# A change to a kernel

A Trainium2 kernel in Tile. Each change is traced through the code before it is run; then its result is given, and at the end why.

## The inputs

From the reference program:

~~~python
D_MODEL = 1024
BATCH = 1
SEQ = 512
DEPTH = 1
CHUNK = 64
D_MIX = 2 * D_MODEL
SSD_WIDTH = D_MIX // 2
SSD_HEAD_DIM = 64
SSD_HEADS = SSD_WIDTH // SSD_HEAD_DIM
SSD_GROUPS = 2
SSD_HPG = SSD_HEADS // SSD_GROUPS
SSD_STATE = 128
SSD_CONV = 4
SSD_CONV_CH = SSD_WIDTH + 2 * SSD_GROUPS * SSD_STATE
SC_WIDTH = D_MIX - SSD_WIDTH
SC_GROUP_DIM = 64
SC_GROUPS = SC_WIDTH // SC_GROUP_DIM
SC_CONV = 3
IN_COLS = SSD_WIDTH + SSD_CONV_CH + SSD_HEADS + 3 * SC_WIDTH
N_EXPERT_GROUPS = 4
EXPERTS_PER_GROUP = 8
N_EXPERTS = N_EXPERT_GROUPS * EXPERTS_PER_GROUP
TOP_K_IN_GROUP = 2
D_FF_EXPERT = D_MODEL // 2
EXPERT_BLOCK = 128
EPS = 1e-6
GRID_W = 64
CTX_LEN = 256
ATT_HEADS = 16
ATT_KV_HEADS = 4
ATT_HEAD_DIM = 64
ATT_GROUP = ATT_HEADS // ATT_KV_HEADS
WINDOW = 128
ATT_BLOCK = 128
ROPE_BASE = 10000.0
ATT_SCALE = ATT_HEAD_DIM ** -0.5
ML_HEADS = 4
ML_QK_DIM = 128
ML_V_DIM = 256
ML_CHUNK = 128
D_FF = 2816
CONV_W = 3
NEG_INF = -1e30
ATT_Q_W = ATT_HEADS * ATT_HEAD_DIM
def setup_inputs(seed=0):
    out = dict(first_inputs(seed))
    for name, value in second_inputs(seed + 1).items():
        if name != "x":
            out[name + "_2"] = value
    return out
def setup_inputs(seed=0):
    import zlib
    import numpy as np
    out = dict(_drawn_inputs(seed))
    spreads = {}
    factors = {'ssd_conv_b': 3.81,
     'ssd_norm': 2.984,
     'final_norm': 2.77,
     'ctx_2': 3.579,
     'b_mod_2': 2.816,
     'norm1_w_2': 8.0,
     'q_norm_w_2': 8.0,
     'k_norm_w_2': 8.0,
     'attn_sink_2': 8.0,
     'ml_norm_w_2': 49.777,
     'norm2_w_2': 8.0,
     'conv_b_2': 8.0}
    for name, (base, spread) in spreads.items():
        noise = np.random.default_rng([zlib.crc32(name.encode()), seed]).standard_normal(out[name].shape)
        drawn = base * np.exp(spread * noise) if base else spread * noise
        out[name] = jnp.asarray(drawn.astype(out[name].dtype))
    for name, factor in factors.items():
        out[name] = (out[name] * factor).astype(out[name].dtype)
    return out
~~~

## The kernel

This version passes the check below. Parts that the changes do not touch are left out, as marked.

~~~python
from collections import deque
from contextlib import ExitStack
from itertools import chain, cycle, islice
import numpy as np
import concourse.bass as bass
import concourse.tile as tile
from concourse import mybir
from concourse.bass import ds
from concourse._compat import with_exitstack
F32 = mybir.dt.float32
F32R = mybir.dt.float32r
BF16 = mybir.dt.bfloat16
# ... lines 13 to 16 left out
PSUM = bass.MemoryType.PSUM
DRAM = bass.MemoryType.DRAM
EPS = 1e-6
P = 128
T = 512
D = 1024
NT = 4
KD = 8
def _cols(v):
    return np.ascontiguousarray(np.asarray(v, np.float32).reshape(-1, P).T)
class Pack:
    def __init__(self):
        self.at = {}
        self.n = 0
    def add(self, name, n):
        self.at[name] = (self.n, n)
        self.n += n
    def __getitem__(self, name):
        o, n = self.at[name]
        return slice(o, o + n)
# ... lines 37 to 45 left out
for _n, _w in (("ident", 128), ("tri", 128), ("ones", 128), ("hid", 16), ("gsum", 32),
# ... lines 47 to 51 left out
ROWS = 36
# ... lines 53 to 55 left out
CL = 256
NSLOT = 64
def host_consts():
    c = np.zeros((P, CS.n), np.float32)
    c[:, CS["ident"]] = np.eye(P)
# ... lines 61 to 92 left out
    def tile(self, shape, dt, tag="", name=None, **kw):
        if tag in self.rows:
            return self.rows[tag][0:shape[0], 0:shape[1]]
        return self.pool.tile(shape, dt, tag=tag, name=name, **kw)
class K:
    def __init__(self, ctx, tc, a, stop=None, start=None):
        self.ctx, self.tc, self.nc, self.a, self.stop, self.start = ctx, tc, tc.nc, a, stop, start
    def split(self, hi, lo, src, eng=None):
        nc = self.nc
        nc.scalar.activation(hi, src, AF.Copy)
# ... lines 103 to 120 left out
    def transpose_split(self, src, tt, hi, lo, nk=KD, pool=None):
        nc = self.nc
        pool, tag = pool or (self.aux, "ax")
        for g in range(nk // 4):
            ps = pool.tile([P, 4, P], F32, tag=tag, name="tps")
            for j in range(4):
                k = g * 4 + j
                nc.tensor.transpose(ps[:, j, :], src[:, k * P:(k + 1) * P], self.ident)
            h = hi[:, g * 4:g * 4 + 4, tt * P:(tt + 1) * P]
            nc.scalar.activation(h, ps, AF.Copy)
# ... lines 131 to 137 left out
    def pool(self, name, bufs=1, side="right"):
# ... lines 139 to 148 left out
    def dense(self, parts, mode, evac, cols=512, nt=NT, tick=None, eng=None):
# ... lines 150 to 152 left out
        ps = [self.mm.tile([P, 512], F32, tag="mm", name=f"mm{i}") for i in range(nb)]
# ... lines 154 to 183 left out
    def run(self):
        self.setup()
        if self.start == "C":
# ... lines 187 to 194 left out
            self.ctx_keys(None)
# ... lines 196 to 202 left out
        else:
            self.phase_a()
            if self.stop == "A":
                self.dump_x()
                self.aux.release()
                self.mm.release()
# ... lines 209 to 213 left out
            if self.stop == "B":
                self.dump_x()
                self.aux.release()
                self.mm.release()
                self.kvp.release()
                self.ringa.release()
                self.xpool.release()
                return
        self.phase_c()
    def setup(self):
        nc, tc, a, ctx = self.nc, self.tc, self.a, self.ctx
        self.const = ctx.enter_context(tc.tile_pool(name="const", bufs=1, side="left"))
        self.ring = ctx.enter_context(tc.tile_pool(name="ring", bufs=3, side="left"))
        self.dram = ctx.enter_context(tc.tile_pool(name="dram", bufs=1, space=DRAM))
        self.mm = self.psum("mm", 4)
        self.aux = self.psum("aux", 4)
        self.mst = self.const.tile([P, 8, 257], F32, name="ml_state")
        self.mcf = self.const.tile([ROWS, 1], F32, name="ml_m")
        self.xpool = self.pool("xp", side="left")
        self.x = self.xpool.tile([P, NT, D], F32, name="x_res")
        self.pv = self.const.tile([P, PV.n], F32, name="pv")
        nc.scalar.dma_start(self.pv, a["pv"])
        for t in range(NT):
            nc.sync.dma_start(self.x[:, t, :], a["x"][0, t * P:(t + 1) * P, :])
        self.ringa = self.pool("ringa", bufs=2, side="left")
        self.set_rings([(self.ring, 3), (self.ringa, 2)])
        self.wide = self.pool("wide")
        self.cst = self.const.tile([P, CS.n], F32, name="cst")
        nc.scalar.dma_start(self.cst, a["cst"])
        self.ident = self.cst[:, CS["ident"]]
        self.tri = self.cst[:, CS["tri"]]
        self.ones = self.cst[:, CS["ones"]]
        self.rw = self.const.tile([P, RW.n], F32, name="rw")
        nc.scalar.dma_start(self.rw, bass.AP(tensor=a["rw"].tensor, offset=a["rw"].offset,
                                             ap=[[0, P], [1, RW.n]]))
        self.mhalf = self.const.tile([P, 8], F32, name="mhalf")
        nc.vector.memset(self.mhalf, -0.5)
        self.rsel = self.const.tile([GR, ROWS], F32R, name="rsel")
        nc.vector.tensor_copy(self.rsel, self.cst[0:GR, CS["rsel"]])
        self.mod = self.dram.tile([2, 6 * D], F32, name="mod")
        self.xd = self.dram.tile([T, D], F32, name="x_spill")
        self.ad = self.dram.tile([2, P, 8, T], F32R, name="att_spill")
        self.yd = self.dram.tile([P, 8, T], F32, name="y_spill")
        self.mod_at = 0
    def mod_steps(self, n):
        for _ in range(n):
            if self.mod_at < 24:
                self.mod_step(self.mod_at)
                self.mod_at += 1
    def mod_step(self, i):
        nc, a = self.nc, self.a
        wm, bm = a["w_mod_2"][0], a["b_mod_2"]
        g, k = divmod(i, KD)
        if i == 0:
            mp = self.const
            cc = self.pv[:, PV["cc"]]
            th = mp.tile([P, 16], F32, name="cth")
            nc.scalar.activation(th, cc, AF.Tanh, scale=0.5)
            sc = mp.tile([P, 16], F32, name="csilu")
            nc.vector.scalar_tensor_tensor(sc, th, 1.0, cc, op0=ALU.add, op1=ALU.mult)
            self.cw = mp.tile([P, KD, 2, 16], F32, name="cw")
            nc.vector.tensor_scalar(self.cw.rearrange("p k r m -> p (k r) m"),
                                    sc[:, :, None].to_broadcast([P, 16, 16]), 0.5, None, op0=ALU.mult)
        if k == 0:
            self.mod_bt = self.bt_pool.tile([P, 512], F32, tag="bt", name="bt")
            for j in range(4):
                o = g * 2048 + j * 512
                nc.scalar.dma_start(self.mod_bt[32 * j:32 * j + 32, :],
                                    bass.AP(tensor=bm.tensor, offset=bm.offset + o, ap=[[0, 32], [1, 512]]))
            self.mod_ps = self.aux.tile([P, 512], F32, tag="ax", name="pmod")
        ps = self.mod_ps
        w = self.load_w(wm[P * k:P * k + P, g * 2048:g * 2048 + 2048], 1, 2048)
        for j in range(4):
            nc.tensor.matmul(ps[32 * j:32 * j + 32, :], self.cw[:, k].rearrange("p r m -> p (r m)"),
                             w[:, 0, j * 512:j * 512 + 512], start=(k == 0), stop=(k == 7),
                             skip_group_check=True)
        if k == KD - 1:
            mt = self.mod_bt
            nc.vector.tensor_add(mt, ps, mt)
            for j in range(4):
# ... lines 294 to 300 stand in the diff
        cx = self.pool("ctxp", side="left")
        self.bt_pool = cx
        bp = self.pool("b_act")
        rt = self.pool("b_rt")
# ... lines 305 to 311 stand in the diff
        self.wsp.release()
        wk = self.pool("b_wk", bufs=1)
        ringl = self.pool("ringl", bufs=2, side="left")
        self.set_rings([(ringm, 2), (self.ring, 3), (self.ringa, 2), (ringl, 2)])
        self.loads = self.expert_loads()
        self.ahead = deque()
        self.prefetch(9)
        gp = self.pool("b_gates")
        rows = RowTiles(gp, self.mst[:, 2:8], ("gic", "gfc", "gna", "gl1", "lp_sg", "lp_qg"))
        gates = chain(self.ctx_keys_norm(rows), self.ctx_gates(rows))
        def one():
            next(gates, None)
        def over():
            for _ in gates:
                pass
            gp.release()
            self.prefetch(9)
            op = self.pool("ovfl")
            self.overflow(op, wk)
            op.release()
            self.ringr = self.pool("ringr", bufs=1)
            self.add_ring(self.ringr)
        def norms():
            self.fn = self.mst[:, 2:8].rearrange("p a b -> p (a b)")[:, 0:D]
            fn = a["final_norm"]
            nc.scalar.dma_start(self.fn, bass.AP(tensor=fn.tensor, offset=fn.offset, ap=[[0, P], [1, D]]))
            self.mod_cols(wk)
        self.experts(bp, wk, ({**{i: one for i in range(1, 8)}, 11: norms}, {8: over}))
        self.ringr.release()
        ringl.release()
        ringm.release()
        wk.release()
        bp.release()
        self.wide.release()
        self.set_rings([(self.ring, 3), (self.ringa, 2)])
    def prefetch(self, n):
        self.ahead.extend(self.load_w(src) for src in islice(self.loads, n))
    def expert_w(self):
        if not self.ahead:
            self.prefetch(1)
        return self.ahead.popleft()
    def expert_loads(self):
        a = self.a
        wg, wu, wd = a["w_gate"][0], a["w_up"][0], a["w_down"][0]
        for e0 in range(0, 32, 2):
            for src in (wg, wu):
                for h in range(2):
                    for i in range(2):
                        yield src[e0 + i][h * 512:h * 512 + 512]
            for dh in range(2):
                for i in range(2):
                    yield wd[e0 + i][:, dh * 512:dh * 512 + 512]
    def kvc_alloc(self):
        self.kvp = self.pool("kvc", side="left")
        self.kc = [self.kvp.tile([P, 4, CL], F32R, name=f"kc{i}") for i in range(2)]
        self.vc = self.kvp.tile([P, 2, 256], F32, name="vc")
        self.hc = [self.kvp.tile([P, KD, CL], F32R, name=f"hcT{i}") for i in range(2)]
        self.ck = self.mst[:, 0:2, 0:256]
        self.cew = self.kvp.tile([P, 2, 8], F32, name="c_ew")
        self.cbc = self.kvp.tile([P, 8, 4], F32, name="c_bc")
    def route(self, bp, rt):
        nc, tc, a = self.nc, self.tc, self.a
        E = 32
        iota = self.cst[:, CS["iota"]]
        riota = self.cst[:, CS["riota"]]
        g, wr = self.route_in
        tris = rt.tile([P, P], BF16, name="tris", bufs=1)
        nc.vector.tensor_sub(tris, self.tri, self.ident)
        oneb = rt.tile([P, P], BF16, name="oneb", bufs=1)
        nc.vector.tensor_copy(oneb, self.ones)
# ... lines 382 to 387 stand in the diff
            hn = hns[t // 2][:, t % 2, :]
            ss = self.xss[:, 0, t:t + 1]
            nc.vector.tensor_add(ss, ss, self.xss[:, 1, t:t + 1])
            last[0] = self.inv_rms(ss, ss, 1.0 / D)
            last[1] = nc.vector.scalar_tensor_tensor(hn, self.x[:, t, :], ss, g, op0=ALU.mult, op1=ALU.mult)
            return hn
        def logits(t, hn):
            hT = hTs[:, :, t % 2 * P:t % 2 * P + P]
            for q in range(2):
                ps = self.aux.tile([P, 4, P], F32, tag="ax", name="tps")
                for j in range(4):
                    k = q * 4 + j
                    nc.tensor.transpose(ps[:, j, :], hn[:, k * P:(k + 1) * P], self.ident)
                if q == 0:
# ... lines 402 to 411 stand in the diff
        for t in range(NT):
            logits(t, hn[t])
# ... lines 414 to 426 stand in the diff
            p = bp if tag in ("posm", "ov", "gsel") else rt
            return p.tile([P] + shape, F32, tag="r_" + tag, name=tag, bufs=1)
        def first_max(v, n, tag):
            m = new([NT, 1], tag + "m")
            nc.vector.tensor_reduce(m, v, op=ALU.max, axis=AX.X)
            eq = new([NT, n], tag + "q")
            nc.vector.tensor_tensor(eq, v, m.to_broadcast([P, NT, n]), op=ALU.is_equal)
            nc.vector.tensor_mul(eq, eq, riota[:, None, :n].to_broadcast([P, NT, n]))
            i = new([NT, 1], tag + "i")
            nc.vector.tensor_reduce(i, eq, op=ALU.max, axis=AX.X)
            nc.vector.tensor_tensor(eq, riota[:, None, :n].to_broadcast([P, NT, n]),
                                    i.to_broadcast([P, NT, n]), op=ALU.is_equal)
            return m, i, eq
        gm, gi, goh = first_max(gl, 4, "g")
        ge = new([NT, 4], "ge")
        nc.vector.tensor_sub(ge, gl, gm.to_broadcast([P, NT, 4]))
        nc.scalar.activation(ge, ge, AF.Exp)
        gw = new([NT, 1], "gw")
        nc.vector.tensor_reduce(gw, ge, op=ALU.add, axis=AX.X)
        es = new([NT, 8], "es")
        em = new([NT, 4, 8], "em")
        nc.vector.tensor_mul(em, el, goh[:, :, :, None].to_broadcast([P, NT, 4, 8]))
        nc.vector.tensor_reduce(es, em.rearrange("p t g e -> p t e g"), op=ALU.add, axis=AX.X)
        m1, i1, oh1 = first_max(es, 8, "e1")
        nc.vector.scalar_tensor_tensor(es, oh1, -3.0e38, es, op0=ALU.mult, op1=ALU.add)
        m2, i2, oh2 = first_max(es, 8, "e2")
        d = new([NT, 1], "d")
        nc.vector.tensor_sub(d, m2, m1)
        nc.scalar.activation(d, d, AF.Exp)
        den = new([NT, 1], "den")
        nc.vector.scalar_tensor_tensor(den, d, 1.0, gw, op0=ALU.add, op1=ALU.mult)
        self.gate = new([NT, 2], "gate")
        nc.vector.reciprocal(self.gate[:, :, 0:1], den)
        nc.vector.tensor_mul(self.gate[:, :, 1:2], self.gate[:, :, 0:1], d)
        sel2 = new([2, NT, 4, 8], "sel2")
        for j, oh in enumerate((oh1, oh2)):
            nc.vector.tensor_mul(sel2[:, j], goh[:, :, :, None].to_broadcast([P, NT, 4, 8]),
                                 oh[:, :, None, :].to_broadcast([P, NT, 4, 8]))
        sel2 = sel2.rearrange("p j t g e -> p j t (g e)")
        sel = new([NT, E], "sel")
        nc.vector.tensor_add(sel, sel2[:, 0], sel2[:, 1])
        selb = rt.tile([P, NT, E], BF16, name="selb", bufs=1)
        nc.vector.tensor_copy(selb, sel)
        pp = self.aux.tile([P, NT + 1, E], F32, tag="ax", name="ppos")
        for t in range(NT + 1):
            for u in range(min(t + 1, NT)):
                nc.tensor.matmul(pp[:, t, :], tris if u == t else oneb, selb[:, u, :], start=(u == 0),
                                 stop=(u == min(t, NT - 1)))
        pos = new([NT + 1, E], "pos")
        nc.vector.tensor_copy(pos, pp)
        cnt = pos[:, NT, :]
        posm = new([NT, E], "posm")
        nc.vector.scalar_tensor_tensor(posm, pos[:, 0:NT, :], 1.0, sel, op0=ALU.add, op1=ALU.mult)
        nc.vector.tensor_scalar(posm, posm, -1.0, None, op0=ALU.add)
        self.posm = posm
        nb = new([E], "nb")
        nc.vector.tensor_scalar(nb, cnt, float(NSLOT), None, op0=ALU.is_gt)
        for k in range(2, T // NSLOT):
            nc.vector.scalar_tensor_tensor(nb, cnt, float(NSLOT * k), nb, op0=ALU.is_gt, op1=ALU.add)
        ov = new([2, E], "ov")
        src = nb
        for i, s in enumerate((1, 2, 4, 8, 16)):
            dst = new([E], f"cs{i}")
            nc.vector.tensor_copy(dst[:, 0:s], src[:, 0:s])
            nc.vector.tensor_add(dst[:, s:], src[:, s:], src[:, :E - s])
            src = dst
        nc.vector.tensor_copy(ov[:, 1], src)
        nc.vector.tensor_sub(ov[:, 0], src, nb)
        self.ov = ov
        self.nov = bp.tile([1, 1], I32, name="nov")
        nc.vector.tensor_copy(self.nov, src[0:1, E - 1:E])
        gs = new([NT, E], "gsel")
        g2 = new([NT, E], "g2")
        nc.vector.tensor_mul(gs, sel2[:, 0], self.gate[:, :, 0:1].to_broadcast([P, NT, E]))
        nc.vector.tensor_mul(g2, sel2[:, 1], self.gate[:, :, 1:2].to_broadcast([P, NT, E]))
        nc.vector.tensor_add(gs, gs, g2)
        self.gsel = gs
        self.gshl = bp.tile([P, NT, E, 2], F32R, name="gshl")
        nc.vector.tensor_copy(self.gshl[:, :, :, 0], gs)
        nc.vector.tensor_sub(self.gshl[:, :, :, 1], gs, self.gshl[:, :, :, 0].bitcast(F32))
    def overflow(self, op, wk):
        nc, tc, a = self.nc, self.tc, self.a
        E, S = 32, NSLOT
# ... lines 510 to 513 left out
        with tc.If(nov > 0), tc.For_i(0, nov, 1) as b:
# ... lines 515 to 535 left out
            pt = new([NT, E], "pt")
            pb = new([NT, 2], "pb")
            ib = i1[:, None, :].to_broadcast([P, NT, E])
            nc.vector.scalar_tensor_tensor(pt, self.posm, 1.0, ib, op0=ALU.add, op1=ALU.mult)
            nc.vector.tensor_reduce(pb[:, :, 0:1], pt, op=ALU.add, axis=AX.X)
            nc.vector.tensor_scalar(pb[:, :, 0:1], pb[:, :, 0:1], r[:, 1:2], None, op0=ALU.add)
            nc.vector.tensor_mul(pt, self.gsel, ib)
            nc.vector.tensor_reduce(pb[:, :, 1:2], pt, op=ALU.add, axis=AX.X)
# ... lines 544 to 551 left out
            for wsrc in (wg, wu):
                ps = self.mm.tile([P, 512], F32, tag="mm", name="opgu")
# ... lines 554 to 562 left out
            hT = self.ffn_mid(wk, pgu[0], pgu[1], S)
            py = [self.mm.tile([P, 512], F32, tag="mm", name=f"opy{i}") for i in range(2)]
            for f in range(4):
# ... lines 566 to 568 left out
                for dh in range(2):
                    nc.tensor.matmul(py[dh][0:S, :], hT[:, f, 0:S], w[:, dh, :], start=(f == 0),
# ... lines 571 to 574 left out
            pt2 = self.aux.tile([P, NT, P], F32, tag="ax", name="oST")
            for t in range(NT):
                nc.tensor.transpose(pt2[0:S, t, :], Sg[:, t, :], self.ident)
            ST = new([NT, P], "oST")[0:S]
            nc.vector.tensor_copy(ST, pt2[0:S])
            for t in range(NT):
                for dh in range(2):
                    dc = slice(dh * 512, dh * 512 + 512)
                    po = self.mm.tile([P, 512], F32, tag="mm", name="opo")
# ... lines 584 to 586 left out
    def ffn_mid(self, wk, pg, pu, np_):
# ... lines 588 to 593 left out
        pt = self.aux.tile([P, 4, P], F32, tag="ax", name="phT")
        for f in range(4):
            nc.tensor.transpose(pt[:, f, :np_], sg[:np_, f * P:(f + 1) * P], self.ident[:np_, :np_])
        hT = wk.tile([P, 4, P], F32, tag="hT", name="hT", bufs=2)
        nc.scalar.activation(hT[:, :, :np_], pt[:, :, :np_], AF.Copy)
        return hT
    def gather(self, xg, S, n):
        nc = self.nc
        for q in range(KD // 2):
            px = self.aux.tile([P, 2, n], F32, tag="ax", name="pxg")
# ... lines 604 to 609 left out
            nc.scalar.activation(xg[:, 2 * q:2 * q + 2, :], px, AF.Copy)
# ... lines 611 to 618 left out
    def take_back(self, wk, S, ST, grp):
        nc = self.nc
        gs = wk.tile([P, 2], F32, tag="gs", name="gs")
        for pr in range(2):
            sc = slice(pr * P, pr * P + P)
            pt = self.aux.tile([P, NT, P], F32, tag="ax", name="pST")
            for t in range(NT):
                nc.tensor.transpose(pt[:, t, :], S[:, t, sc].bitcast(F32), self.ident)
            nc.scalar.activation(ST[:, pr, :], pt.rearrange("p t c -> p (t c)"), AF.Copy)
            pg = self.aux.tile([P, 4], F32, tag="ax", name="pgs")
# ... lines 629 to 637 left out
    def experts(self, bp, wk, extra):
        nc = self.nc
        SST = self.wide.tile([P, 2 * D], F32R, tag="cva", name="SST")
        S = SST[:, 0:D].rearrange("p (t c) -> p t c", t=NT)
        ST = SST[:, D:2 * D].rearrange("p (r c) -> p r c", r=2)
        xg = self.wide.tile([P, KD, 4 * NSLOT], F32, tag="u", name="xg")
        for grp in range(8):
            self.dispatch(S, xg, grp)
            for pr in range(2):
# ... lines 647 to 650 left out
                for _ in range(2):
                    ps = self.mm.tile([P, 512], F32, tag="mm", name="pgu")
# ... lines 653 to 656 left out
                    for k in range(KD):
                        for i in range(2):
                            c = (pr * 2 + i) * NSLOT
                            nc.tensor.matmul(ps[64 * i:64 * i + 64, :], xg[:, k, c:c + NSLOT],
                                             ws[i][k // 4][:, k % 4, :], start=(k == 0), stop=(k == KD - 1),
                                             skip_group_check=True)
# ... lines 663 to 665 left out
                hT = self.ffn_mid(wk, pgu[0], pgu[1], P)
                if 2 * grp + pr in extra[0]:
                    extra[0][2 * grp + pr]()
                for dh in range(2):
                    dc = slice(dh * 512, dh * 512 + 512)
                    ws = [self.expert_w() for i in range(2)]
                    py = self.mm.tile([P, 512], F32, tag="mm", name="pyd")
                    for f in range(4):
                        for i in range(2):
                            nc.tensor.matmul(py[64 * i:64 * i + 64, :], hT[:, f, 64 * i:64 * i + 64],
                                             ws[i][:, f, :], start=(f == 0), stop=(f == 3),
                                             skip_group_check=True)
                    g1 = gs[:, pr:pr + 1]
                    nc.scalar.activation(yh[:, dc], py, AF.Copy, scale=g1)
                    nc.vector.scalar_tensor_tensor(yl[:, dc], py, g1, yh[:, dc].bitcast(F32),
                                                   op0=ALU.mult, op1=ALU.subtract)
                for t in range(NT):
                    for dh in range(2):
                        dc = slice(dh * 512, dh * 512 + 512)
                        po = self.aux.tile([P, 512], F32, tag="ax", name="pcomb")
# ... lines 686 to 705 left out
    def phase_a_body(self, act, wk):
# ... lines 707 to 749 left out
        psd = self.aux.tile([P, T], F32, tag="ax", name="psd")
# ... lines 751 to 766 left out
        for half in range(2):
            u = self.wide.tile([P, 4, T], F32, tag="u", name="u")
            cv = self.wide.tile([P, 4, T], F32, tag=("cva", "cvb")[half], name="cv")
            def ev_c(i, ps):
                nc.scalar.activation(u[:, i, :], ps, AF.Copy)
# ... lines 772 to 778 left out
            stat = self.aux.tile([P, T], F32, tag="ax", name="stat")
# ... lines 780 to 801 left out
            for i in range(4):
                pb = self.aux.tile([P, T], F32, tag="ax", name="pb")
# ... lines 804 to 812 left out
        for g in range(2):
            pz = self.aux.tile([P, T], F32, tag="ax", name="pz")
# ... lines 815 to 841 left out
        for dh in range(2):
# ... lines 843 to 847 left out
            dcol = slice(dh * 512, dh * 512 + 512)
# ... lines 849 to 873 left out
    def headnorm_rope(self, wk, src, nh, rope, t):
# ... lines 875 to 882 left out
        for h in range(2):
            a, b = slice(32 * h, 32 * h + 32), slice(32 - 32 * h, 64 - 32 * h)
# ... lines 885 to 890 left out
    def k_stack(self, wk, kr, dst, cols, bufs=1):
        nc = self.nc
        for pr in range(2):
# ... lines 894 to 896 left out
            nc.scalar.activation(ks[:, :, 0], src, AF.Copy)
            nc.vector.tensor_sub(ks[:, :, 1], src, ks[:, :, 0].bitcast(F32))
            pt = self.aux.tile([P, 2, 2, P], F32, tag="ax", name="pks")
            for h in range(2):
                for j in range(2):
                    nc.tensor.transpose(pt[:, h, j, :],
                                        ks[:, h, j].rearrange("p r d -> p (r d)").bitcast(F32), self.ident)
            for j in range(2):
                nc.scalar.activation(dst[j][:, 2 * pr:2 * pr + 2, cols], pt[:, :, j, :], AF.Copy)
    def gate_rows(self, wk, rp, hi, lo, n, tag, tags=("gwp", "gwh", "gwl")):
# ... lines 907 to 910 left out
        ps = self.aux.tile([P, 512], F32, tag="ax", name="pgr")
        for k0 in range(0, KD, 4):
            ks = slice(k0, k0 + 4)
# ... lines 914 to 937 left out
    def ml_rows(self, rp, gi, gf, n, init, tag):
# ... lines 939 to 945 left out
        for d in range(2):
            r = slice(32 * d, 32 * d + 4)
            def v(ap):
                return ap[:, ::-1] if d else ap
            for c in range(n // P):
                cs = slice(c * P, c * P + P)
# ... lines 952 to 961 left out
    def ml_prev(self, rp, mo, nc_, init, tag):
# ... lines 963 to 965 left out
        f, g = slice(0, 4), slice(32, 36)
# ... lines 967 to 977 left out
    def u_cols(self, rp, u, n, tag):
        nc = self.nc
        k = n // P
        pt = self.aux.tile([P, k, ROWS], F32, tag="ax", name="pu")
        for c in range(k):
            nc.tensor.transpose(pt[:, c, :], u[:, c * P:c * P + P], self.ident[0:ROWS, 0:ROWS])
        uc = rp.tile([P, k, ROWS], F32, tag="uc" + tag, name="uc")
        nc.vector.tensor_copy(uc, pt)
# ... lines 986 to 990 left out
    def mod_cols(self, pool):
# ... lines 992 to 997 left out
        ps = self.aux.tile([P, 32], F32, tag="ax", name="pmc")
        nc.tensor.transpose(ps, rows, self.ident[0:32, 0:32])
# ... lines 1000 to 1003 left out
    def norm_mod(self, pool, src, i, t, hi, lo):
# ... lines 1005 to 1011 left out
        nc.scalar.activation(hn, src, AF.Copy, scale=r)
        yield
        y = pool.tile([P, KD, P], F32, tag="y", name="y", bufs=2)
        tc = slice(t * P, t * P + P)
        for g in range(2):
            ps = self.aux.tile([P, 4, P], F32, tag="ax", name="tps")
            for j in range(4):
                k = 4 * g + j
                nc.tensor.transpose(ps[:, j, :], hn[:, k * P:(k + 1) * P], self.ident)
# ... lines 1021 to 1026 left out
            gs = slice(4 * g, 4 * g + 4)
            self.split(hi[:, gs, tc], lo[:, gs, tc], y[:, gs, :])
    def ctx_norm(self):
# ... lines 1030 to 1049 left out
        g, wr = rin[:, 0:D], rin[:, D:D + KD * 36].rearrange("p (k c) -> p k c", k=KD)
        nf = a["norm_ffn"]
        nc.sync.dma_start(g, bass.AP(tensor=nf.tensor, offset=nf.offset, ap=[[0, P], [1, D]]))
        nc.sync.dma_start(wr, a["wr"].rearrange("(k p) c -> p k c", p=P))
        self.route_in = g, wr
    def ctx_transpose(self):
        for t in range(2):
            self.transpose_split(self.hcn[:, t, :], t, self.hc[0], self.hc[1], pool=(self.mm, "mm"))
# ... lines 1058 to 1060 left out
    def ctx_keys(self, tick):
        nc = self.nc
        def ev(t, ps):
            nc.scalar.activation(self.ck[:, t, :], ps[:, 0:256], AF.Copy)
            nc.scalar.activation(self.vc[:, t, :], ps[:, 256:512], AF.Copy)
        self.ctx_dense(AK, ev, tick, self.nc.gpsimd)
    def ctx_keys_norm(self, cx):
        for t in range(2):
# ... lines 1069 to 1071 left out
            self.k_stack(cx, kr, self.kc, slice(t * P, t * P + P))
    def ctx_gates(self, cx):
# ... lines 1074 to 1092 left out
        pb = self.aux.tile([P, 8, 4], F32, tag="ax", name="pml")
# ... lines 1094 to 1107 left out
    def ctx_state(self, cx, tick):
# ... lines 1109 to 1112 left out
        def ev_k(t, ps):
            nc.scalar.activation(mk[:, t, :], ps, AF.Copy, scale=float(P) ** -0.5)
        self.ctx_dense(MK, ev_k, tick)
        for hf in range(2):
            def ev_v(t, ps):
                nc.scalar.activation(mv[:, t, 2 * hf:2 * hf + 2, 0:256], ps.rearrange("p (h v) -> p h v", h=2),
                                     AF.Copy)
            self.ctx_dense(MV + 512 * hf, ev_v, tick)
        for i in range(2):
            for d in range(2):
                c = i if d == 0 else 1 - i
                for h in range(4):
# ... lines 1125 to 1128 left out
                    ps = self.aux.tile([P, 257], F32, tag="ax", name="pst")
                    nc.tensor.matmul(ps, kw, mv[:, c, h, :], start=True, stop=True)
                    C = self.mst[:, j, :]
                    if i == 0:
                        nc.scalar.activation(C, ps, AF.Copy)
# ... lines 1134 to 1137 left out
    def phase_c(self):
# ... lines 1139 to 1143 left out
        pt = self.pool("c_tmp", bufs=2)
        cx = self.pool("ctx2", side="left")
        self.wsp = self.pool("wspx", bufs=2, side="left")
        norms = self.c_norms(pt, hi, lo)
# ... lines 1148 to 1152 left out
        pt.release()
# ... lines 1154 to 1157 left out
    def c_norms(self, pt, hi, lo):
        nc = self.nc
        for t in range(NT):
            xn = pt.tile([P, D], F32, tag="xn", name="xn")
            self.rms_rows(pt, self.x[:, t, :], self.fn, xn, True)
            yield
            nc.gpsimd.dma_start(self.xd[t * P:t * P + P, :], xn)
            yield from self.norm_mod(pt, xn, 0, t, hi, lo)
            yield
    def att_stage(self, ph, hi, lo, w):
# ... lines 1168 to 1180 left out
        nc.vector.tensor_copy(idr, self.ident)
# ... lines 1182 to 1187 left out
        def rope_tables(wr, name):
            cw = pa.tile([P, NT, 64], F32, name="cw" + name)
            sw = pa.tile([P, NT, 64], F32, name="sw" + name)
            for h in range(2):
                x, y = slice(32 * h, 32 * h + 32), slice(32 - 32 * h, 64 - 32 * h)
                nc.vector.tensor_mul(cw[:, :, x], cos, wr[:, None, x].to_broadcast([P, NT, 32]))
                nc.vector.scalar_tensor_tensor(sw[:, :, x], sin, -1.0 if h == 0 else 1.0,
                                               wr[:, None, y].to_broadcast([P, NT, 32]), op0=ALU.mult,
# ... lines 1196 to 1218 left out
        def ev_kv(raw, t, ps):
            nc.scalar.activation(raw[:, 0:256], ps[:, 0:256], AF.Copy)
            nc.scalar.activation(v[:, t, :], ps[:, 256:512], AF.Copy)
        def ev_q(raw, t, ps):
            nc.scalar.activation(raw, ps, AF.Copy)
        def keys(raw):
            for t in range(NT):
                kr = self.headnorm_rope(wk, raw[t][:, 0:256], 4, kt, t)
                self.k_stack(wk, kr, kst, slice(t * P, t * P + P), 2)
                yield
        def queries(raw, qst):
            for t in range(NT):
                for hf in range(2):
# ... lines 1232 to 1234 left out
                    nc.scalar.activation(qs[:, :, 0, :], q3, AF.Copy)
                    nc.vector.tensor_sub(qs[:, :, 1, :], q3, qs[:, :, 0, :].bitcast(F32))
                    pq = self.tile_tr("pqs")
                    for h in range(4):
                        nc.tensor.transpose(pq[:, h, :],
                                            qs[:, h].rearrange("p r d -> p (r d)").bitcast(F32), self.ident)
                    nc.scalar.activation(qst[:, 4 * hf:4 * hf + 4, t * P:t * P + P], pq, AF.Copy)
                    yield
        def attend(pr, qst, queries):
            self.aux.release()
            self.mm.release()
            sps = self.psum("scores", 3)
            self.mm = self.psum("att", 2)
            self.tr = self.mm, "mm"
# ... lines 1249 to 1265 left out
            self.mm.release()
            sps.release()
            self.mm = self.psum("mm", 4)
            self.aux = self.psum("aux", 4)
            self.tr = self.aux, "ax"
        def to_T(dst, scale):
            def ev(i, ps):
                nc.scalar.activation(dst[:, i, :], ps, AF.Copy, scale=scale)
            return ev
        self.tr = self.aux, "ax"
# ... lines 1276 to 1291 left out
    def att_scores(self, wk, sps, kst, mask, idr, nsink, u):
# ... lines 1293 to 1296 left out
        ms = slice(P if qb == 0 else 0, 2 * P if qb == NT - 1 else 3 * P)
# ... lines 1298 to 1301 left out
        def head(i):
            kv, h = u.heads[i][0], h0[i]
            ps = sps.tile([P, 8, P], F32, tag="sc", name="psc").rearrange("p j s -> p (j s)")
            pl, pc = ps[:, a:4 * P], ps[:, 4 * P:4 * P + CL]
            nc.tensor.matmul(pl, u.qs[i], kst[0][:, kv, c0 * P:c0 * P + n], start=True, stop=False)
            nc.tensor.matmul(pc, u.qs[i], kst[0][:, kv, T:T + CL], start=True, stop=False)
            nc.tensor.matmul(pl, u.qs[i], kst[1][:, kv, c0 * P:c0 * P + n], start=False, stop=False)
            nc.tensor.matmul(pc, u.qs[i], kst[1][:, kv, T:T + CL], start=False, stop=True)
            nc.tensor.matmul(pl, idr, mask[:, ms], start=False, stop=True)
# ... lines 1311 to 1324 left out
            for k in range(4):
                pk = u.p[k][:, :n + CL]
                if k < 2:
                    nc.scalar.activation(pk, pk, AF.Copy, scale=r[:, k:k + 1])
# ... lines 1329 to 1331 left out
    def att_values(self, wk, v, u):
# ... lines 1333 to 1335 left out
        def block(s):
            pt = self.mm.tile([P, 4, P], F32, tag="mm", name="ppt")
            for i in range(4):
                nc.tensor.transpose(pt[:, i, :], u.p[i][:, s * P:(s + 1) * P], self.ident)
            PT[s] = wk.tile([P, 4, P], F32, tag="PT", name="PT", bufs=6)
            if s not in (1, 4):
                nc.vector.tensor_copy(PT[s], pt)
            else:
                nc.scalar.activation(PT[s], pt, AF.Copy)
            if s < nk - 1:
                return
            po = self.mm.tile([P, 2, P], F32, tag="mm", name="pav")
            for s in range(nk):
                vs = u.c0 + s if s < u.nl else 4 + s - u.nl
                for x in range(2):
                    kv = 2 * u.pr + x
                    nc.tensor.matmul(po[64 * x:64 * x + 64], v[:, vs, kv * 64:kv * 64 + 64],
                                     PT[s][:, 2 * x:2 * x + 2, :], start=(s == 0), stop=(s == nk - 1),
                                     skip_group_check=True)
            k = u.pr * 4 + u.g2 * 2
            cs = slice(u.qb * P, u.qb * P + P)
# ... lines 1357 to 1361 left out
    def ml_decays(self, hi, lo):
# ... lines 1363 to 1392 left out
        for h in range(4):
            pS = self.aux.tile([P, NT, P], F32, tag="ax", name="pS")
            for c in range(NT):
                cs = slice(c * P, c * P + P)
                nc.tensor.matmul(pS[:, c, :], self.mkT[:, h, cs], self.mqT[:, h, cs], start=True, stop=True)
            for d in range(2):
# ... lines 1399 to 1402 left out
                pM = self.aux.tile([P, NT, P], F32, tag="ax", name="pM")
# ... lines 1404 to 1410 left out
                pW = self.aux.tile([P, NT, P], F32, tag="ax", name="pW")
# ... lines 1412 to 1420 left out
    def ml_stage(self, ph, hi, lo, w):
        nc, a = self.nc, self.a
        pao = self.pool("c_ao", side="left")
        at = [pao.tile([P, 8, T], F32R, name=f"attT{j}") for j in range(2)]
        py = self.pool("c_y", side="left")
# ... lines 1426 to 1441 left out
        for c in range(NT):
            pk = self.aux.tile([P, 4, P], F32, tag="ax", name="pk")
            for h in range(4):
                nc.tensor.transpose(pk[:, h, :], self.mkT[:, h, c * P:c * P + P], self.ident)
            nc.scalar.activation(mk[:, c, :], pk.rearrange("p h d -> p (h d)"), AF.Copy)
        nc.vector.memset(mv[:, :, :, 256:257], 1.0)
        for hf in range(2):
            def ev(t, ps):
                nc.scalar.activation(mv[:, t, 2 * hf:2 * hf + 2, 0:256], ps.rearrange("p (h v) -> p h v", h=2),
                                     AF.Copy)
            self.dense([(w[:, MV + 512 * hf:MV + 512 * hf + 512], hi, lo, KD)], "N", ev)
        for i in range(NT):
            for h in range(4):
                for d in range(2):
                    c = i if d == 0 else NT - 1 - i
                    j = 4 * d + h
                    cs = slice(c * P, c * P + P)
                    C = self.mst[:, j, :]
                    pn = self.aux.tile([P, 257], F32, tag="ax", name="pn")
# ... lines 1461 to 1467 left out
                    if i < 2:
                        nc.scalar.activation(dst, pn[:, 0:256], AF.Copy, scale=s[:, 1:2])
# ... lines 1470 to 1472 left out
                    if i < NT - 1:
# ... lines 1474 to 1476 left out
                        pst = self.aux.tile([P, 257], F32, tag="ax", name="pst")
# ... lines 1478 to 1534 left out
        for th in range(2):
            ts = slice(2 * P * th, 2 * P * th + 2 * P)
            for dh in range(2):
                dc = slice(dh * 512, dh * 512 + 512)
# ... lines 1539 to 1547 left out
    def branch(self, wk, hi, lo, w, gcol, wb, bh, bl, first, gth, tick=None):
        nc = self.nc
        for b in range(2):
# ... lines 1551 to 1559 left out
            else:
                yb = wk.tile([P, 4, T], F32, tag="yb", name="yb2", bufs=2)
                nc.gpsimd.dma_start(yb, self.yd[:, 4 * b:4 * b + 4, :])
                def ev_m(i, ps):
# ... lines 1564 to 1567 left out
                    nc.scalar.activation(yh, g, AF.Copy, scale=0.5)
# ... lines 1569 to 1585 left out
    def ffn_stage(self):
# ... lines 1587 to 1595 left out
        pt = self.pool("f_tmp")
        for t in range(NT):
            for _ in self.norm_mod(pt, self.x[:, t, :], 1, t, hi, lo):
                pass
        pt.release()
        self.aux.release()
        mm1, mm2 = self.mm, self.psum("mm2", 4)
# ... lines 1603 to 1614 left out
        for b in range(6):
# ... lines 1616 to 1630 left out
            self.mm = next(mms)
            self.dense([(wu[:, c0:c0 + n * P], hi, lo, KD)], "T", ev_a, cols=n * P)
            c0 += NFF * P
            self.mm = next(mms)
# ... lines 1635 to 1640 left out
        for dh in range(2):
            dc = slice(dh * 512, dh * 512 + 512)
# ... lines 1643 to 1648 left out
            self.mm = next(mms)
# ... lines 1650 to 1656 left out
    def ssd_dt(self, act, wk, psd):
        nc = self.nc
        H = 16
        dtT = wk.tile([16, T], F32, tag="rz", name="dtT")
        nc.vector.tensor_scalar(dtT, psd[0:16, :], self.pv[0:16, PV["dt_bias"]], None, op0=ALU.add)
        pt = self.aux.tile([P, NT, H], F32, tag="ax", name="ptd")
        for c in range(NT):
            nc.tensor.transpose(pt[:, c, :], dtT[:, c * P:(c + 1) * P], self.ident[0:16, 0:16])
# ... lines 1665 to 1668 left out
        nc.vector.tensor_copy(v, pt.rearrange("p c h -> p (c h)"))
# ... lines 1670 to 1683 left out
        pac = self.aux.tile([P, 2, N], F32, tag="ax", name="pac")
# ... lines 1685 to 1697 left out
        pr = self.aux.tile([P, T], F32, tag="ax", name="pr")
        for c in range(NT):
            nc.tensor.transpose(pr[0:48, c * P:(c + 1) * P], ac[:, c, :], self.ident)
        rowhl = act.tile([48, T], F32R, name="rowhl")
        nc.scalar.activation(rowhl, pr[0:48, :], AF.Copy)
# ... lines 1703 to 1718 left out
    def ssd_bc(self, bcg):
        nc = self.nc
        for g in range(2):
            BT, CT = bcg[:, g, :], bcg[:, 2 + g, :]
            pb = self.aux.tile([P, NT, P], F32, tag="ax", name="pB")
            pg = self.aux.tile([P, NT, P], F32, tag="ax", name="pG")
            for c in range(NT):
                cs = slice(c * P, (c + 1) * P)
                nc.tensor.transpose(pb[:, c, :], BT[:, cs], self.ident)
                nc.tensor.matmul(pg[:, c, :], BT[:, cs], CT[:, cs], start=True, stop=True)
            nc.scalar.activation(bcg[:, 4 + g, :], pb.rearrange("p c l -> p (c l)"), AF.Copy)
            nc.vector.tensor_mul(bcg[:, 6 + g, :].rearrange("p (c l) -> p c l", c=NT), pg,
                                 self.tri[:, None, :].to_broadcast([P, NT, P]))
    def ssd(self, act, wk, bcg, yg, hid, g):
# ... lines 1733 to 1740 left out
        hs = slice(g * 8, g * 8 + 8)
# ... lines 1742 to 1745 left out
        for c in range(NT):
            px = self.aux.tile([P, 8, 64], F32, tag="ax", name="px")
            for j in range(4):
                nc.tensor.transpose(px[:, 2 * j:2 * j + 2, :], yg[:, j, c * P:(c + 1) * P], self.ident)
# ... lines 1750 to 1755 left out
            pst = self.aux.tile([P, 512], F32, tag="ax", name="pst")
# ... lines 1757 to 1765 left out
        for hp in range(4):
            py = self.aux.tile([P, T], F32, tag="ax", name="py")
            MT, CE = [], []
            for s in range(2):
                h = 8 * g + 2 * hp + s
                pr = self.aux.tile([P, T], F32, tag="ax", name="prow")
                nc.tensor.matmul(pr, hid[:, h:h + 1].to_broadcast([48, P]), rowhl, start=True, stop=True)
                m = wk.tile([P, T], F32, tag="MT", name="MT")
                for c in range(NT):
                    cs = slice(c * P, (c + 1) * P)
# ... lines 1776 to 1785 left out
            for c in range(NT):
                cs = slice(c * P, (c + 1) * P)
                for s in range(2):
                    q = (2 * hp + s) * 64
                    nc.tensor.matmul(py[s * 64:s * 64 + 64, cs], s16[:, c, q:q + 64], MT[s][:, cs],
                                     start=True, stop=(c == 0), skip_group_check=True)
                if c:
                    for s in range(2):
                        q = (2 * hp + s) * 64
                        nc.tensor.matmul(py[s * 64:s * 64 + 64, cs], s16[:, 3 + c, q:q + 64],
                                         CE[s][:, cs.start - P:cs.stop - P], start=False, stop=True,
                                         skip_group_check=True)
# ... lines 1798 to 1833 left out
def device_inputs(i):
    d = {n: np.ascontiguousarray(i[n]) for n in DIRECT}
    d["cst"], d["ct"] = host_consts(), host_consts2()
    d["pv"], d["rw"], d["wr"] = host_pv(i), host_rw(i), host_wr(i)
# ... lines 1838 to 1856 left out
~~~

## The check

Each version is built for the chip and then run in the instruction-level simulator with its race detector on. The run must end, and the outputs must be finite and agree with the reference within bounds. A version can fail by a data race, a semaphore race, a deadlock, NaN or inf, wrong values, a read of memory that it has not written, or a refusal by the build. The simulator fills memory that was never written with NaN and refuses most reads of bytes that still belong to an earlier tile. Tile gives a tile its slot at its first write; tiles of one tag take their slots in the order in which the code first writes them, while other ready work may be reordered; a deadlock over slots is found when the kernel is built.

## Change 1, to the kernel above

~~~diff
--- before.py
+++ after.py
@@ -294,7 +294,7 @@
                 o = g * 2048 + j * 512
                 nc.scalar.dma_start(self.mod[:, o:o + 512], mt[32 * j:32 * j + 32:16, :])
     def phase_b(self):
-        nc, a = self.nc, self.a
+        nc, tc, a = self.nc, self.tc, self.a
         self.kvc_alloc()
         ringm = self.pool("ringm", bufs=2, side="left")
         self.wsp = self.pool("wspb", bufs=2, side="left")
@@ -305,7 +305,8 @@
         for _ in self.ctx_in:
             pass
         self.route(bp, rt)
-        self.ctx_keys(None)
+        with tc.issue_after(self.route_last[0].ins):
+            self.ctx_keys(None)
         self.mod_steps(4)
         rt.release()
         cx.release()
@@ -382,6 +383,8 @@
         self.hh = bp.tile([P, NT, D], F32R, name="hn_hi")
         self.hl = bp.tile([P, NT, D], F32R, name="hn_lo")
         pl = self.aux.tile([P, T], F32, tag="ax", name="plog")
+        lgT = rt.tile([100, T], F32, name="lgT")
+        pt = self.mm.tile([P, 2, NT, 36], F32, tag="mm", name="plt")
         hTs = rt.tile([P, KD, 2 * P], F32, name="hnT_f")
         hns = [self.wide.tile([P, 2, D], F32, tag=n, name="hn_f") for n in ("cva", "cvb")]
         def norm(t):
@@ -402,10 +405,17 @@
                     nc.vector.tensor_copy(hT[:, 4 * q:4 * q + 4, :], ps)
                 else:
                     nc.scalar.activation(hT[:, 4 * q:4 * q + 4, :], ps, AF.Copy)
+            tc = slice(t * P, (t + 1) * P)
             for k in range(KD):
-                nc.tensor.matmul(pl[0:36, t * P:(t + 1) * P], wr[:, k, :], hT[:, k, :], start=(k == 0),
-                                 stop=(k == KD - 1))
-        last = [None, None]
+                i = k % 2
+                nc.tensor.matmul(pl[64 * i:64 * i + 36, tc], wr[:, k, :], hT[:, k, :], start=(k < 2),
+                                 stop=(k >= KD - 2), skip_group_check=True)
+            nc.vector.tensor_copy(lgT[0:36, tc], pl[0:36, tc])
+            nc.scalar.activation(lgT[64:100, tc], pl[64:100, tc], AF.Copy)
+            for i in range(2):
+                nc.tensor.transpose(pt[:, i, t, :], lgT[64 * i:64 * i + 36, tc],
+                                    self.ident[64 * i:64 * i + 36, 64 * i:64 * i + 36])
+        last = self.route_last = [None, None]
         hn = [norm(t) for t in range(NT)]
         with tc.issue_after(last[0].ins), tc.issue_after(last[1].ins):
             self.ctx_transpose()
@@ -414,13 +424,9 @@
         with tc.issue_after(last[0].ins):
             for t in range(NT):
                 self.split(self.hh[:, t, :], self.hl[:, t, :], hn[t], (nc.gpsimd, nc.vector)[t // 2])
-        lgT = rt.tile([36, T], F32, name="lgT")
-        nc.vector.tensor_copy(lgT, pl[0:36, :])
-        pt = self.aux.tile([P, NT, 36], F32, tag="ax", name="plt")
-        for t in range(NT):
-            nc.tensor.transpose(pt[:, t, :], lgT[:, t * P:(t + 1) * P], self.ident[0:36, 0:36])
         lg = rt.tile([P, NT, 36], F32, name="lg", bufs=1)
-        nc.vector.tensor_copy(lg, pt)
+        nc.vector.tensor_copy(lg, pt[:, 0])
+        nc.vector.tensor_add(lg, lg, pt[:, 1])
         gl = lg[:, :, 0:4]
         el = lg[:, :, 4:36].rearrange("p t (g e) -> p t g e", g=4)
         def new(shape, tag):
~~~

### Trace

1. The diff, hunk by hunk.
 - `phase_b` head: `tc` becomes a local name.
 - `phase_b` after `route`: `ctx_keys(None)` is traced inside `tc.issue_after(self.route_last[0].ins)`.
 - `route` allocations: `lgT` [100, 512] F32 moves up in pool `rt`; `pt` becomes [P, 2, 4, 36] F32 in `self.mm`, tag "mm".
 - `logits`: the eight matmuls are split by k parity onto `pl[0:36]` and `pl[64:100]`, with new start/stop flags; per t there are a Vector copy, a Scalar copy and two transposes into `pt`.
 - `last` is also kept as `self.route_last`.
 - Tail: the old copy and four transposes go; `lg` is now a copy of `pt[:, 0]` plus an add of `pt[:, 1]`.

2. Names. Does `tc = slice(...)` hide the context? It is assigned inside the nested `logits`, whose printed body never uses a context. `with tc.issue_after(last[0].ins)` stands in `route`, where `tc` is still `self.tc`. `norm` fills `last[0]` on each call, and all four calls come before `phase_b` reads `self.route_last[0]`. It therefore holds the t=3 result of `inv_rms`, not None. Closed by the line `hn = [norm(t) for t in range(NT)]`.

3. Can the new ordering edge close a cycle? `ctx_keys` is traced after `route` returns, and its target is an earlier instruction from `norm(3)`. That target needs `self.xss` and `self.x`, not any output of `ctx_keys`. The edge runs from earlier to later code on one engine, so it adds no backward edge.

4. Slots. `pt` takes an "mm" slot at its first write, transpose i=0 of t=0. `self.ctx_transpose()`, which uses `(self.mm, "mm")`, is traced before the logits loop, so its tiles come first in tag order. From the first `pt` write to the `lg` add, the printed code first-writes no other "mm" tile. `ctx_keys` comes later, when both readers of `pt` have been traced. Within `logits`, the two "ax" tiles per t share four slots with `pl`, as before. No slot cycle is visible.

5. Size and shape. `pt` needs 2·4·36·4 = 1152 bytes per partition, inside one 2048-byte bank. `lgT` needs 2048 bytes per partition in `rt` in both versions; only its partition count rises from 36 to 100. Rows 36:64 are never written, and the reads cover only 0:36 and 64:100. No unwritten bytes are read.

6. Accumulation in `pl`. For t=0: k=0 writes `pl[0:36, 0:128]` with start true; k=1 writes `pl[64:100, 0:128]` with start true; k=2..5 have neither flag; k=6 and k=7 stop. Does k=1's start clear the even group's bits? The Trainium skill's PSUM page says a first_mm clears bits over the bank times the written quadrants. The even group's 36 columns touch quadrants 0 and 1, and the odd group's touch 2 and 3. They are disjoint. For t=1, t=2 and t=3 the start clears bits of finished columns, not their data, and no further accumulation lands there. The sums are sound, and each half holds four of the eight k terms.

7. Matmul operand positions. Both parities have K=128 from partition 0, so both use the full row span and column starts 0 and 64. `experts` likewise writes `ps[64 * i:64 * i + 64, :]` from full-K operands. These two streams differ in column tile and in quadrant, so simultaneous access to one bank is permitted.

8. Copies. The Vector engine copies `pl[0:36, tc]` into `lgT[0:36, tc]`; the Scalar engine copies 64:100. They read different quadrants of `pl`. The t=1 matmuls into `pl` must wait for the t=0 readers, since cross-engine accesses to one bank within a tensor are serialised. The final `tensor_add(lg, lg, pt[:, 1])` has one PSUM input, within the Vector engine's limit. F32 is legal throughout.

9. Transpose arithmetic. The input `lgT[64*i:64*i+36, tc]` is [36, 128]; the identity block at rows and columns 64:100 is an exact 36×36 identity; the output `pt[:, i, t, :]` is [128, 36]. Adding `pt[:, 0]` and `pt[:, 1]` gives the full logits with one reassociated fp32 sum. The values are right if both writes land.

10. Which part of the array does each transpose use? A transpose is a matmul contracting over the input's partitions. For i=0 these are 0:36, row groups 0 and 1. For i=1 they are 64:100, row groups 2 and 3. These are two different row tiles. Both write all 128 output partitions, so all four quadrants, at byte offsets t·144 and 576 + t·144 of one tile. That tile is a single bank.

11. Is anything between them? For t=0 the Tensor queue holds transpose i=0, then transpose i=1, with nothing between. Transpose 0 waits for the Vector copy; transpose 1 waits for the Scalar copy. Even if the Scalar copy is itself ordered after the Vector copy because both read `pl`, it does not wait for transpose 0. No increment made on completion of transpose 0 is waited on by transpose 1. The same pair recurs at t=1, t=2 and t=3.

12. Does Tensor queue order suffice? The Trainium skill's PSUM page says that different row tiles may not access one bank at the same time, that software must synchronise them, and that two TensorE writes from different row tiles into one bank × quadrant were measured raising a collision. The TensorE page says matmuls on different row groups run concurrently, starting about 4 ns apart, so ordered starts and ends still overlap. The automatic bank tracking gives two Tensor instructions queue order only, which is not enough across row tiles.

13. Could timing hide it? The Scalar copy may delay transpose 1 past the end of transpose 0 on some schedules. That is chance spacing, not an ordering, since the two copies wait only on `pl`. In the removed code all four transposes read `lgT` rows from partition 0 with `ident[0:36, 0:36]`. They formed one row tile, so queue order sufficed there.

14. Weighing. Names, slots, accumulation bits, bounds and arithmetic close. The remaining fault is the pair of transposes from row tiles 0 and 64 into the one bank of `pt`, present on every t with no semaphore between them. The forecast is a PSUM bank conflict between two unordered Tensor writes. The doubt is whether the spacing between the two copies, or the detector's treatment of same-engine writes, lets it through.

Verdict before the run: it fails with a data race (chance of passing: 27 in 100).

### Result

The version failed with a data race.

~~~text
PsumBankConflict: PSUM bank conflict (core 0): PE WRITE(plt_3133) and the earlier PE WRITE(plt_3133) both use PSUM bank 0, partitions 0-31, and nothing orders them: the earlier instruction is PE instruction #1865 and engine PE is only synchronized with PE instructions through #1864. PSUM collision: two Tensor Engine matmuls from different row tiles (stationary operands at SBUF partitions 0 and 64, tiling mode 64x128) write the same PSUM bank quadrant (partitions 0-127 and 0-127) without ordering. The PE array runs different row tiles of one tiling mode concurrently; on trn2 this is NRT error 1004 (PSUM_COLLISION) at 4 or more fp32 columns per matmul and silently wrong sums at 1-2 columns.
Prior Instruction I-3207 :  PE Matmult wait:S[DVE_49]>=431 out=[dt.float32@plt_3133_set:[[288, 128], [1, 36]]] in=[dt.float32@cst_87_set:[[572, 36], [1, 36]], dt.float32@lgT_3132_set:[[512, 36], [1, 128]]] start_tensor_calc=True stop_tensor_calc=True is_transpose=True tile_size=(64, 128) tile_position=(0, 0) 
Current Instruction I-3208 :  PE Matmult wait:S[Activation_49]>=218 out=[dt.float32@plt_3133_set+144:[[288, 128], [1, 36]]] in=[dt.float32@cst_87_set+36672:[[572, 36], [1, 36]], dt.float32@lgT_3132_set+32768:[[512, 36], [1, 128]]] start_tensor_calc=True stop_tensor_calc=True is_transpose=True tile_size=(64, 128) tile_position=(64, 0) 
~~~

## Trying a fix

Steps 10 to 12 found it: I-3207 and I-3208 are the i=0 and i=1 transposes, at tile positions (0, 0) and (64, 0), both writing `plt_3133`. A repair must give each row tile its own PSUM tile; placing both operands at partition 0 would lose the split.

~~~diff
--- before.py
+++ after.py
@@ -385,5 +385,5 @@
         pl = self.aux.tile([P, T], F32, tag="ax", name="plog")
         lgT = rt.tile([100, T], F32, name="lgT")
-        pt = self.mm.tile([P, 2, NT, 36], F32, tag="mm", name="plt")
+        pt = [self.mm.tile([P, NT, 36], F32, tag="mm", name=f"plt{i}") for i in range(2)]
         hTs = rt.tile([P, KD, 2 * P], F32, name="hnT_f")
         hns = [self.wide.tile([P, 2, D], F32, tag=n, name="hn_f") for n in ("cva", "cvb")]
@@ -414,5 +414,5 @@
             nc.scalar.activation(lgT[64:100, tc], pl[64:100, tc], AF.Copy)
             for i in range(2):
-                nc.tensor.transpose(pt[:, i, t, :], lgT[64 * i:64 * i + 36, tc],
+                nc.tensor.transpose(pt[i][:, t, :], lgT[64 * i:64 * i + 36, tc],
                                     self.ident[64 * i:64 * i + 36, 64 * i:64 * i + 36])
         last = self.route_last = [None, None]
@@ -426,6 +426,6 @@
                 self.split(self.hh[:, t, :], self.hl[:, t, :], hn[t], (nc.gpsimd, nc.vector)[t // 2])
         lg = rt.tile([P, NT, 36], F32, name="lg", bufs=1)
-        nc.vector.tensor_copy(lg, pt[:, 0])
-        nc.vector.tensor_add(lg, lg, pt[:, 1])
+        nc.vector.tensor_copy(lg, pt[0])
+        nc.vector.tensor_add(lg, lg, pt[1])
         gl = lg[:, :, 0:4]
         el = lg[:, :, 4:36].rearrange("p t (g e) -> p t g e", g=4)
~~~

Two live tiles never share a bank, so the i=0 and i=1 transposes now write different banks, and within each bank every transpose comes from one row tile. The cost is a second of the four `mm` slots, held until the `lg` add; `ctx_transpose` is traced earlier and `ctx_keys` later, so no slot cycle is visible. PSUM stays at eight banks. A fault that the first one hid, likely in the left-out `ctx_keys` lines, is the remaining doubt. Chance of passing: 86 in 100.

The patched version passed the check.

The run confirms the separate tiles; no chip ran the patched version. It cures the fault, keeps the parity split and the early transposes of the change, and gives up one more `mm` slot. "must give each row tile its own PSUM tile" is too strong: a wait between the pair would also do. "would lose the split" is false: the matmuls into `pl` make it. "left-out `ctx_keys` lines" is wrong: `ctx_keys` is printed, `ctx_dense` is not.

## Why change 1 failed

The deciding rule stands in the message and in the Trainium skill's PSUM page: row tiles of one mode run concurrently, so two may not write one bank and quadrant without synchronisation. Before the change, all four transposes into `plt` started at partition 0, one row tile, so queue order sufficed. A chip is exposed too: each transpose writes 36 fp32 columns. Whether the Scalar copy spaces them apart there is not run.

The trace in hindsight. Steps 10 to 12 decided it. The result settles the doubt in step 14 about the detector's treatment of same-engine writes, and shows that the copy spacing of step 13 does not count as an order. Step 6's parity split of `pl` and step 3's edge both stand in the patched version, which passed; step 3's account of the edge's target rests partly on the unprinted `inv_rms`.

To carry over. When a transpose or matmul is split by operand start partition, work out each piece's row tile, its tiling mode and its output bank and quadrants: pieces from different row tiles of one tiling mode that write one bank and quadrant need an order beyond the TensorE queue, or separate banks.
